# A change to a kernel

A Trainium2 kernel in Tile. Each change is traced through the code before it is run; then its result is given, and at the end why.

## The inputs

From the reference program:

~~~python
D_MODEL = 1024
BATCH = 1
SEQ = 2048
DEPTH = 1
DEC_BATCH = 1
DEC_SEQ = 2048
PAST_LEN = 128
HEAD_DIM = 64
N_HEADS = 8
N_KV_HEADS = 2
Q_PER_KV = N_HEADS // N_KV_HEADS
ATTN_WIDTH = N_HEADS * HEAD_DIM
KV_WIDTH = N_KV_HEADS * HEAD_DIM
N_FGROUPS = 8
FGROUP_DIM = 64
F_WIDTH = N_FGROUPS * FGROUP_DIM
MIX_WIDTH = ATTN_WIDTH + F_WIDTH
IN_WIDTH = ATTN_WIDTH + 2 * KV_WIDTH + ATTN_WIDTH + F_WIDTH + F_WIDTH
PLE_DIM = 256
GRID_W = 64
Q_BLOCK = 128
ROPE_THETA = 10000.0
EPS = 1e-6
kernel_name = "hybrid_gqa_fnet_encoder"
_drawn_inputs = setup_inputs
def setup_inputs(seed: int = 0) -> dict:
    key = jax.random.key(seed)
    ks = jax.random.split(key, 16)
    f32 = jnp.float32
    nrm = lambda k, shape, s: jax.random.normal(k, shape, f32) * s
    return {
        "x_prompt": nrm(ks[0], (BATCH, SEQ, D_MODEL), 1.0),
        "x_sample": nrm(ks[1], (DEC_BATCH, DEC_SEQ, D_MODEL), 1.0),
        "p_prompt": nrm(ks[2], (DEPTH, BATCH, SEQ, PLE_DIM), 1.0),
        "p_sample": nrm(ks[3], (DEPTH, DEC_BATCH, DEC_SEQ, PLE_DIM), 1.0),
        "g_norm": 1.0 + nrm(ks[4], (DEPTH, D_MODEL), 0.02),
        "w_in": nrm(ks[5], (DEPTH, D_MODEL, IN_WIDTH), D_MODEL ** -0.5),
        "g_q": 1.0 + nrm(ks[6], (DEPTH, HEAD_DIM), 0.02),
        "g_k": 1.0 + nrm(ks[7], (DEPTH, HEAD_DIM), 0.02),
        "w_fmix": nrm(ks[8], (DEPTH, N_FGROUPS, FGROUP_DIM, FGROUP_DIM), FGROUP_DIM ** -0.5),
        "w_out": nrm(ks[9], (DEPTH, MIX_WIDTH, D_MODEL), MIX_WIDTH ** -0.5),
        "g_ple": 1.0 + nrm(ks[10], (DEPTH, D_MODEL), 0.02),
        "w_ple_gate": nrm(ks[11], (DEPTH, D_MODEL, D_MODEL), D_MODEL ** -0.5),
        "w_ple": nrm(ks[12], (DEPTH, PLE_DIM, D_MODEL), PLE_DIM ** -0.5),
        "g_final": 1.0 + nrm(ks[13], (D_MODEL,), 0.02),
    }
def setup_inputs(seed=0):
    import zlib
    import numpy as np
    out = dict(_drawn_inputs(seed))
    spreads = {}
    factors = {'g_norm': 7.738,
     'g_q': 8.0,
     'g_k': 8.0,
     'g_ple': 64.0,
     'g_final': 7.503,
     'p_prompt': 2.987,
     'p_sample': 2.979,
     'w_ple_gate': 4.461,
     'w_ple': 2.982}
    for name, (base, spread) in spreads.items():
        noise = np.random.default_rng([zlib.crc32(name.encode()), seed]).standard_normal(out[name].shape)
        drawn = base * np.exp(spread * noise) if base else spread * noise
        out[name] = __import__('jax').numpy.asarray(drawn.astype(out[name].dtype))
    for name, factor in factors.items():
        out[name] = (out[name] * factor).astype(out[name].dtype)
    return out
~~~

## The kernel

This version passes the check below. Parts that the changes do not touch are left out, as marked.

~~~python
import math
from contextlib import ExitStack
import numpy as np
import concourse.bass as bass
import concourse.tile as tile
import concourse.bass_isa as bass_isa
from concourse import mybir
F32 = mybir.dt.float32
F16 = mybir.dt.float16
I32 = mybir.dt.int32
AF = mybir.ActivationFunctionType
ALU = mybir.AluOpType
AX = mybir.AxisListType
PSUM = bass.MemoryType.PSUM
SEQ = 2048
DM = 1024
NT = 16
HD = 64
EPS = 1e-6
U_SC = 2.0 ** 8
W_EXP = 14
QK_EXP = 9
V_SC = 2.0 ** -18
K_ONE = 2.0 ** 12
CAP = 5.0
FILL = 755.0
AHEAD = 13
PVG = 4
NBF = 5
NW = 16
AH = 2
FP = 2
RATE = 1.15
# ... lines 34 to 40 stand in the diff
ALL = {_E.PE, _E.Activation, _E.DVE, _E.Pool, _E.SP}
SPLIT3 = ((0, 0), (0, 1), (1, 0))
def token_order():
    p = np.arange(64)
    order = np.zeros((NT, 128), int)
    order[0, :64] = 16 * p
    order[8, :64] = 16 * p + 8
    for t in (0, 8):
        order[t, 64:] = (SEQ - order[t, :64]) % SEQ
    order[0, 64] = SEQ // 2
    p = np.arange(128)
    for t in range(1, 8):
        order[t] = 16 * (p // 16 + 8 * (p % 16)) + t
        order[t + 8] = SEQ - order[t]
    return order
def shape_constants():
    f = np.float32
    order = token_order()
    inv = (f(10000.0) ** (-np.arange(16, dtype=f) / f(16))).astype(f)
    row = np.repeat(np.arange(32, dtype=f), 64)
    col = np.tile(np.arange(64, dtype=f), 32)
    ar, ac = row[:, None] * inv, col[:, None] * inv
# ... lines 63 to 69 left out
    for v, t in enumerate((0, 8, 1)):
        r = (order[t] - t) // 16
        for g, ms in enumerate(groups):
            for i, m in enumerate(ms):
# ... lines 74 to 76 left out
    def spectrum(g, tok):
# ... lines 78 to 80 left out
        mm = 128 - m if conj else m
        i, slot = (0, 1) if mm == 64 else (groups[g].index(mm), 0)
        for t in range(NT):
# ... lines 84 to 87 left out
            re[(2 * i + slot) * 16 + t], im[(2 * i + slot) * 16 + t] = w.real, w.imag
            if mm not in (0, 64):
# ... lines 90 to 100 left out
    c2x = np.zeros((128, 128))
    c2x[:, 0] = (a - b) / 2
    c = np.arange(64)
    a = 2 * np.pi * (np.outer(c, c) % 64) / 64
    sc = 1.0 / math.sqrt(2048 * 64)
    m12 = np.stack([np.cos(a), np.sin(a)], 1) * sc
    m12 = np.concatenate([m12, m12], -1)
    ident = np.eye(128)
    return dict(
        c_rope=np.ascontiguousarray(rope),
        c_dft1=c1.astype(f),
        c_dft2=c2.reshape(8, 128, 256).astype(f),
        c_dft2x=c2x.astype(f),
        c_m12=np.ascontiguousarray(m12.astype(f)),
        c_ident=ident.astype(f),
    )
class Build:
    def __init__(self, ctx, tc, a, y):
        self.ctx, self.tc, self.nc = ctx, tc, tc.nc
        self.a, self.y = a, y
        nc = self.nc
# ... lines 122 to 128 stand in the diff
        self.ahead = iter(())
        self.nw2k = 10
        self.sc = {}
        d = lambda n, s, t: nc.dram_tensor(n, s, t, kind="Internal").ap()
        self.qTd = [d(f"qTd{s}", (NT, 128, 8, 128), F16) for s in range(2)]
        self.kTd = [d(f"kTd{s}", (2, 128, NT // 2, 3, 128), F16) for s in range(2)]
        self.vd = [d(f"vd{s}", (2, 128, NT, 64), F32) for s in range(2)]
        self.gd = [d(f"gd{s}", (128, NT, 512), F32) for s in range(2)]
        self.gfd = [d(f"gfd{s}", (NT, 128, 512), F32) for s in range(2)]
        self.fod = [d(f"fod{s}", (NT, 128, 512), F32) for s in range(2)]
        self.agd = [d(f"agd{s}", (2, 512, SEQ), F32) for s in range(2)]
        self.bdd = d("bdd", (128, 2, 4, 128), F32)
# ... lines 141 to 149 stand in the diff
            return [-1]
        tk = [None]
        def go():
            fn()
            tk[0] = self.nflush
        (self.d1 if first else self.dq).append(go)
        return tk
    def defer_slow(self, fn):
        if self.dq is None:
            fn()
            return [-1]
        tk = [None]
        def go():
            fn()
            tk[0] = self.nflush - 1
        self.slow.append(go)
        return tk
    def run_slow(self, n):
        for _ in range(min(n, len(self.slow))):
            self.slow.pop(0)()
    def flush1(self):
# ... lines 171 to 173 left out
    def flush(self):
        self.flush1()
        q, self.dq = self.dq, []
        for fn in q:
            fn()
        self.nflush += 1
    def after(self, ticket, more=0):
        while self.dq is not None and (ticket[0] is None or self.nflush <= ticket[0] + more):
            yield None
    def keep(self, name, shape, dt=F32):
        return self.const.tile(shape, dt, name=name, tag=name)
    def rsqrt(self, x, n, u="", e=None, st=None):
        st = st or self.st
        e = e or self.nc.vector
        tl = lambda m: st.tile([128, n], F32, name=f"rs{u}{n}_{m}", tag=f"rs{u}{n}_{m}", bufs=2)
        y, hx = tl("y"), tl("hx")
        e.tensor_scalar(out=y[:].bitcast(I32), in0=x.bitcast(I32), scalar1=-0.5, scalar2=float(0x5F3759DF),
                        op0=ALU.mult, op1=ALU.add)
        e.tensor_scalar(out=hx[:], in0=x, scalar1=-0.5, scalar2=None, op0=ALU.mult)
        for it in range(3):
# ... lines 194 to 198 left out
            if e is self.nc.vector:
                e.scalar_tensor_tensor(out=w[:], in0=t[:], scalar=c, in1=y[:], op0=ALU.add, op1=ALU.mult)
            else:
                e.tensor_scalar(out=t[:], in0=t[:], scalar1=c, scalar2=None, op0=ALU.add)
                e.tensor_tensor(out=w[:], in0=t[:], in1=y[:], op=ALU.mult)
            if it == 2:
                e.tensor_tensor(out=z[:], in0=y[:], in1=w[:], op=ALU.add)
            y = z
        return y
    def pow2(self, name, m, exp):
        nc, st = self.nc, self.st
        mm = st.tile([128, 1], F32, name="p2_mm")
        nc.gpsimd.partition_all_reduce(mm[:], m, 128, bass_isa.ReduceOp.max)
        return self.pow2_all(name, mm, exp)
    def pow2_all(self, name, mm, exp):
        nc, st = self.nc, self.st
        p = st.tile([128, 1], F32, name="p2_p")
        nc.vector.tensor_scalar(out=p[:], in0=mm[:], scalar1=1e-30, scalar2=None, op0=ALU.max)
# ... lines 217 to 220 left out
        nc.vector.tensor_scalar(out=s[:].bitcast(I32), in0=p[:].bitcast(I32), scalar1=-1,
                                scalar2=(254 + exp) << 23, op0=ALU.mult, op1=ALU.add)
# ... lines 223 to 232 left out
    def weights(self, blocks, stage, ahead):
        nc, st = self.nc, self.st
        sl = {}
        def load(i):
            if i < 8 * len(blocks):
                _, src, cols, _, _ = blocks[i // 8]
                sl[i] = stage(i % 8, cols)
                nc.sync.dma_start(sl[i], src[i % 8 * 128:(i % 8 + 1) * 128, :])
# ... lines 241 to 243 left out
        for b, (name, src, cols, g, dest) in enumerate(blocks):
            mx = st.tile([128, 8], F32, name="w_mx")
            for k in range(8):
                nc.vector.tensor_reduce(out=mx[:, k:k + 1], in_=sl[8 * b + k], op=ALU.max, axis=AX.X,
                                        apply_absolute_value=True)
                yield 0.0
            if g is not None:
                m2 = st.tile([128, 8], F32, name="w_m2")
                nc.vector.tensor_tensor(out=m2[:], in0=mx[:], in1=g[:], op=ALU.mult)
                mx = m2
            m1 = st.tile([128, 1], F32, name="w_m1")
            nc.vector.tensor_reduce(out=m1[:], in_=mx[:], op=ALU.max, axis=AX.X, apply_absolute_value=True)
            mm = st.tile([128, 1], F32, name="p2_mm")
            nc.gpsimd.partition_all_reduce(mm[:], m1[:], 128, bass_isa.ReduceOp.max)
            yield 0.0
            s, i = self.pow2_all("w_" + name, mm, W_EXP)
            self.sc[name] = i
            if g is not None:
                gs = st.tile([128, 8], F32, name="w_gs")
# ... lines 263 to 265 left out
            for k in range(8):
                w = sl.pop(8 * b + k)
                f = gs[:, k:k + 1] if g is not None else s[:]
                nc.scalar.activation(dest[:, 0, k, :], w, AF.Copy, scale=f)
# ... lines 270 to 274 left out
    def weight_far(self, name, src, cols, g, pool):
        nc, st = self.nc, self.st
        sl, ahead, nk = {}, AH, src.shape[0] // 128
        def load(j):
            if j < 2 * nk:
                sl[j] = pool.tile([128, 512], F32, name="w_st", tag="w2k", bufs=self.nw2k)
                nc.sync.dma_start(sl[j][:, :cols], src[j % nk * 128:(j % nk + 1) * 128, :])
# ... lines 282 to 284 left out
        mx = st.tile([128, 8], F32, name="w_mx")
        for k in range(nk):
            load(k + ahead)
            self.defer(lambda w=sl.pop(k), k=k: nc.vector.tensor_reduce(
                out=mx[:, k:k + 1], in_=w[:, :cols], op=ALU.max, axis=AX.X, apply_absolute_value=True))
            yield
        f = [None] * nk
        def scale():
            m = mx
            if g is not None:
                m = st.tile([128, 8], F32, name="w_m2")
                nc.vector.tensor_tensor(out=m[:], in0=mx[:], in1=g[:], op=ALU.mult)
            m1 = st.tile([128, 1], F32, name="w_m1")
            nc.vector.tensor_reduce(out=m1[:], in_=m[:, :nk], op=ALU.max, axis=AX.X, apply_absolute_value=True)
            s, self.sc[name] = self.pow2("w_" + name, m1[:], W_EXP)
            f[:] = [s[:]] * nk
            if g is not None:
                gs = st.tile([128, 8], F32, name="w_gs")
                nc.vector.tensor_scalar(out=gs[:], in0=g[:], scalar1=s[:], scalar2=None, op0=ALU.mult)
                f[:] = [gs[:, k:k + 1] for k in range(nk)]
        self.defer(scale)
        self.wd[name] = nc.dram_tensor("wd_" + name, (128, 2, nk, cols), F16, kind="Internal").ap()
        for _ in range(3):
            yield
        for k in range(nk):
            load(k + nk + ahead)
            w = sl.pop(k + nk)
            o = pool.tile([128, 2, 512], F16, name="w_o", tag="w2k", bufs=self.nw2k)
            nc.scalar.activation(o[:, 0, :cols], w[:, :cols], AF.Copy, scale=f[k])
            def low(k=k, w=w, o=o):
# ... lines 315 to 317 left out
            self.defer(low)
            yield
    def embed_rows(self, pool):
        nc, st = self.nc, self.st
        src = [self.a[n].rearrange("a o (t r) d -> r (a o t) d", t=NT) for n in ("p_prompt", "p_sample")]
        self.ptd = nc.dram_tensor("ptd", (2 * NT, 128, 4, 128), F16, kind="Internal").ap()
        self.pb = self.keep("pb", [128, 2 * NT])
        tl = {}
        def load(i):
            if i < NT:
                tl[i] = pool.tile([128, 2, 256], F32, name="p_in", tag="w2k", bufs=self.nw2k)
                j = 2 * i % NT
                nc.sync.dma_start(tl[i][:], src[2 * i // NT][:, j:j + 2, :])
# ... lines 331 to 334 left out
        for i in range(NT):
            load(i + 2)
            x, b = tl.pop(i), self.pb[:, 2 * i:2 * i + 2]
            nc.vector.tensor_reduce(out=b, in_=x[:], op=ALU.max, axis=AX.X, apply_absolute_value=True)
# ... lines 339 to 341 left out
            f = st.tile([128, 2], F32, name="p_f")
            nc.vector.tensor_scalar(out=f[:].bitcast(I32), in0=b.bitcast(I32), scalar1=-1,
                                    scalar2=(254 + W_EXP) << 23, op0=ALU.mult, op1=ALU.add)
            yield
            hl = pool.tile([128, 2, 2, 256], F16, name="p_hl", tag="w2k", bufs=self.nw2k)
            for t in range(2):
                nc.scalar.activation(hl[:, t, 0, :], x[:, t, :], AF.Copy, scale=f[:, t:t + 1])
# ... lines 349 to 359 left out
    def mm(self, ps, lhs, rhs, n=512, ks=8):
        i = 0
        for k in range(ks):
            for ia, ib in SPLIT3:
                self.nc.tensor.matmul(ps, lhs(ia, k), rhs(ib, k), start=(i == 0), stop=(i == 3 * ks - 1))
                i += 1
            if k + 1 < ks:
                yield 3 * n / 2400
        yield 3 * n / 2400
# ... lines 369 to 389 left out
    def setup2(self, tmp):
        nc, a, st = self.nc, self.a, self.st
        self.gqk = []
        for n in ("g_q", "g_k"):
            gb = self.gb[n]
            m = st.tile([128, 1], F32, name="g_m")
            nc.vector.tensor_reduce(out=m[:], in_=gb[:], op=ALU.max, axis=AX.X, apply_absolute_value=True)
            s, i = self.pow2_all(n, m, QK_EXP)
            self.sc[n] = i
# ... lines 399 to 405 left out
            self.gqk.append(t)
    def channel_map(self, pool):
        nc, a = self.nc, self.a
        tl = lambda n, *s: pool.tile(list(s), F32, name=n, tag="w2k", bufs=self.nw2k)
        m12, wf, bd = tl("m12", 64, 2, 128), tl("wfm", 64, 8, 64), [tl("bd", 128, 4, 128) for _ in range(2)]
# ... lines 411 to 414 left out
        for _ in range(4):
            yield
        for v in range(2):
            ps = self.bank()
# ... lines 419 to 424 left out
    def scales(self):
        st = self.st
        for n in ("q", "kv"):
            self.inv(n)
        for n in ("q", "kv"):
            t = self.mul1("sq_" + n, self.sc["inv_" + n][:], self.sc["inv_" + n][:])
            self.sc["ms_" + n] = self.scaled("ms_" + n, t[:], 1.0 / HD)
        t = self.mul1("qk_i", self.sc["g_q"][:], self.sc["g_k"][:])
        self.sc["s_scale"] = self.scaled("s_scale", t[:], HD ** -0.5)
        self.sc["s_nscale"] = self.scaled("s_nscale", t[:], -(HD ** -0.5))
    def inv(self, n):
        self.sc["inv_" + n] = self.scaled("inv_" + n, self.sc[n][:], 1.0 / U_SC)
    def scale_f(self):
        self.inv("f")
    def scale_gf(self):
        self.inv("gf")
        self.sc["h_gf"] = self.scaled("h_gf", self.sc["inv_gf"][:], 0.5)
    def scale_ga(self):
        self.inv("ga")
        self.sc["h_ga"] = self.scaled("h_ga", self.sc["inv_ga"][:], 0.5)
    def scale_a(self):
        t = self.mul1("va_i", self.sc["inv_kv"][:], self.sc["h_ga"][:])
        self.sc["a_bound"] = t
        self.sc["a_scale"] = self.scaled("a_scale", t[:], 1.0 / V_SC)
    def scales3(self):
        for n in ("pg0", "pg1"):
            self.sc["h_" + n] = self.scaled("h_" + n, self.sc[n][:], 0.5 / U_SC)
        for n in ("wp0", "wp1"):
            h = self.scaled("h_" + n, self.sc[n][:], 0.5 * 2.0 ** -W_EXP)
            self.sc["p_" + n] = self.keep("p_" + n, [128, 2 * NT])
            self.nc.vector.tensor_scalar(out=self.sc["p_" + n][:], in0=self.pb[:], scalar1=h[:], scalar2=None,
                                         op0=ALU.mult)
    def xrow(self, s, t):
        v = self.a["x_prompt" if s == 0 else "x_sample"]
        return v.rearrange("o (t r) d -> t (o r) d", t=NT)[t]
    def project(self, P, PU, W, early, wkv, wq, wga, bg, mid):
        nc, st = self.nc, self.st
        CH, NC = 2, NT // 2
# ... lines 463 to 466 left out
        X, SU, R, HL, U, Z, QN, T1, QS, VL, RT, PQ, PK, KD, KS = ({} for _ in range(15))
        stores, stores_next = [], []
        ok = lambda j: j is not None and 0 <= j < n
# ... lines 470 to 492 left out
        def newton(iq, iu, sq):
            ms = P.tile([128, 11 * CH], F32, name="n_ms", bufs=2)
            q, u = ms[:, :10 * CH].rearrange("p (t h) -> p t h", t=CH), ms[:, 10 * CH:]
            if sq is not None:
                ss = P.tile([128, CH, 10], F32, name="q_ss", bufs=2)
# ... lines 498 to 535 left out
        def mm_q(i, tt):
            PQ[i, tt] = self.bank()
            uc = U[i]
            self.drain(self.mm(PQ[i, tt][:], lambda b, k: uc[:, tt, b, k, :], lambda b, k: W["q"][:, b, k, :]))
        def mm_kv(i, tt):
            PK[i, tt] = self.bank()
            uc = U[i]
            self.drain(self.mm(PK[i, tt][:, :256], lambda b, k: uc[:, tt, b, k, :], lambda b, k: W["kv"][:, b, k, :],
                               256))
        def mm_tile(i, tt):
# ... lines 546 to 558 left out
            def late():
                nc.vector.tensor_reduce(out=self.vmax[s][:, t:t + 1], in_=pkv[:, 128:256], op=ALU.max, axis=AX.X,
                                        apply_absolute_value=True)
                stores_next.append(lambda: nc.sync.dma_start(
                    self.vd[s][:, :, t, :].rearrange("v p d -> p v d"), vs[:, tt]))
# ... lines 564 to 595 left out
        def hi_q(i):
            t1 = T1[i]
            qs = P.tile([128, CH, 8, 2, 64], F16, name="qs", bufs=1)
            ks = P.tile([128, 2, 3, CH, 64], F16, name="ks", bufs=1)
# ... lines 600 to 603 left out
        def lo_q(i):
            s, c = steps[i]
            t1 = T1.pop(i)
            qs, ks = QS.pop(i)
# ... lines 608 to 637 left out
        def append(i):
            sweeps.append(self.sweep_chunk(*steps[i], U.pop(i), P, self.WF))
# ... lines 640 to 650 left out
        def iteration(i):
# ... lines 652 to 692 left out
            if i == n + 3:
                self.drain(bg)
                self.drain(self.ahead)
# ... lines 696 to 698 left out
        both = lambda f, i: [f(i, tt) for tt in range(CH)]
# ... lines 700 to 705 left out
        for _ in range(3):
# ... lines 707 to 713 left out
        for _ in range(4):
# ... lines 715 to 717 left out
        for _ in range(5):
# ... lines 719 to 726 left out
        for _ in range(4):
# ... lines 728 to 766 left out
    def sweep_f(self, s, c, uc, pool, W):
        nc = self.nc
        CH = 2
# ... lines 770 to 792 left out
    def sweep_ga(self, s, c, uc, pool, W):
        nc = self.nc
        CH = 2
# ... lines 796 to 814 left out
    def fourier2(self, pool, hook):
# ... lines 816 to 845 left out
        def mix(t, fT, fx):
# ... lines 847 to 859 left out
            def both():
                for y in range(2):
                    nc.vector.tensor_tensor(out=fo[y][:], in0=ps[:], in1=fo[1][:],
                                            op=ALU.subtract if y else ALU.add)
                    nc.gpsimd.tensor_tensor(out=fo[y][:], in0=fo[y][:], in1=GF.pop((t, y))[:], op=ALU.mult)
            def fin():
                for y in range(2):
                    c = 2 * (t % 8) + y
                    nc.vector.tensor_reduce(out=self.fmax[t // 8][:, c:c + 1], in_=fo[y][:], op=ALU.max,
                                            axis=AX.X, apply_absolute_value=True)
                    tiles(nc.sync.dma_start, t, y, self.fod, fo[y], False)
            self.defer(both, True)
            self.tick = self.defer(lambda: self.defer(lambda: self.defer(lambda: self.defer(fin))))
# ... lines 873 to 878 left out
        while todo:
            todo.pop(0)()
        for _ in range(3):
            yield None
        prev = iter(())
        for t in range(16):
            if t == 10:
                yield from self.after(half, 3)
                yield "half"
            loads(t + FP)
            g, c = [G.pop((t, i)) for i in range(2)], C.pop(t)
            fT = pool.tile([128, 4, 2, 128], F32, name="fT", bufs=2)
            fx = None
            for i in range(2):
                ps = self.bank()
# ... lines 894 to 896 left out
                nc.scalar.activation(fT[:, :, :, 64 * i:64 * i + 64], ps[:].rearrange("p (r y d) -> p r y d", r=4, y=2),
                                     AF.Copy, scale=self.sc["h_gf"][:])
# ... lines 899 to 901 left out
                u = next(prev, None)
                if u is not None:
                    yield u
            if t % 8 == 0:
# ... lines 906 to 908 left out
                ps = self.bank()
# ... lines 910 to 912 left out
                nc.scalar.activation(fx[:], ps[:].rearrange("p (r d) -> p r d", r=4), AF.Copy,
                                     scale=self.sc["h_gf"][:])
                yield 0.86
            prev = mix(t, fT, fx)
        yield from prev
        yield from self.after(self.tick, 3)
    def unit_order(self):
        units = []
        for s in range(2):
            a, b = [[(s, kv, t) for t in range(NT)] for kv in range(2)]
            head, tail = (a[:LAG], []) if s else ([], b[NT - LAG:])
            a, b = a[len(head):], b[:NT - len(tail)]
            mix = sorted([((i + 0.5) / len(a), 0, x) for i, x in enumerate(a)] +
                         [((i + 0.5) / len(b) + 1e-3, 1, x) for i, x in enumerate(b)])
            units += head + [x for _, _, x in mix] + tail
        return units
    def attention(self, kvp):
        nc, st = self.nc, self.st
        units = self.unit_order()
        n = len(units)
        last = {units[u][:2]: u for u in range(n)}
# ... lines 934 to 944 left out
        def load_q(u):
# ... lines 946 to 949 left out
            for b, q in enumerate((q1, q2)):
# ... lines 951 to 953 left out
        def scores(u, j):
# ... lines 955 to 957 left out
            todo = [] if j else [(kone, MR.pop(u))]
# ... lines 959 to 961 left out
            for i, (w, q) in enumerate(todo):
                for e in range(2):
                    sl = slice(64 * e, 64 * e + 64)
                    nc.tensor.matmul(S[u][e][:], w[sl], q[sl].rearrange("p h q -> p (h q)"), start=j == i == 0,
                                     stop=i + 1 == len(todo), skip_group_check=True)
            for e in range(2):
                nc.scalar.activation(p[:, e, :], S[u][e][:], AF.Exp, scale=self.sc["s_scale"][:])
            if j == 1:
                ACC[u] = pool.tile([128, 2, 512], F32, name="acc", bufs=2)
                nc.gpsimd.tensor_tensor(out=ACC[u][:], in0=P[u, 0][:], in1=p[:], op=ALU.add)
            elif j > 1:
                nc.gpsimd.tensor_tensor(out=ACC[u][:], in0=ACC[u][:], in1=p[:], op=ALU.add)
            if j == 7:
                nc.gpsimd.tensor_tensor(out=ACC[u][:, 0, :], in0=ACC[u][:, 0, :], in1=ACC[u][:, 1, :], op=ALU.add)
                del Q[u], S[u]
                if u == last[s, kv]:
                    for b in range(2):
                        del kt[s, kv, b]
        def maxima(u, k, first=False):
            s, kv, t = units[u]
            h, half = k // 2, k % 2
            if first:
                ps = [self.psX.tile([128, 512], F32, name="ps_x")[:] for _ in range(2)]
# ... lines 985 to 987 left out
            for c in range(2):
                sl = slice(64 * c, 64 * c + 64)
                nc.tensor.matmul(ps[c], Q[u][0][sl, h, :], kt[s, kv, half][sl, :, 0, :], start=True, stop=True)
            if k == 0:
                MX[u] = st.tile([128, 4, 2, 2 if first else 1], F32, name="a_mx", tag=f"a_mx{int(first)}", bufs=2)
# ... lines 993 to 996 left out
            for c, x in enumerate(ps if first else [pm[:]]):
                nc.vector.reduce_max(MX[u][:, h, half, c:c + 1], x, axis=AX.X)
            if k < 7:
                return
            mx = MX.pop(u)
            m = st.tile([128, 4], F32, name="a_m4", bufs=2)
            nc.vector.tensor_reduce(out=m[:], in_=mx[:].rearrange("p h a b -> p h (a b)"), op=ALU.max, axis=AX.X)
            M4[u] = m
        def negate(u):
            m = M4.pop(u)
            nc.scalar.activation(nm[:].rearrange("p (e c) -> p e c", e=2)[:, :, 0:4],
                                 m[:].unsqueeze(1).to_broadcast([128, 2, 4]), AF.Copy, scale=-1.0 / K_ONE)
        def max_rows(u):
            ps = self.bank()
# ... lines 1011 to 1014 left out
        def pv(u, j0):
# ... lines 1016 to 1019 left out
            for j in range(j0, j0 + PVG):
                p = P.pop((u, j))
# ... lines 1022 to 1025 left out
            if j0 + PVG == 8:
                if u == last[s, kv]:
# ... lines 1028 to 1030 left out
        def gather(u):
            o = O.pop(u)
            tb = pool.tile([128, 2, 128], F32, name="tb", bufs=1)
            at = pool.tile([128, 2, 128], F32, name="at", bufs=2)
            AT[u] = at
            ov = o[:].rearrange("p (c e q) -> p e c q", e=2, q=128)
            for e in range(2):
                nc.scalar.activation(tb[64 * e:64 * e + 64], ov[64 - 64 * e:128 - 64 * e, e], AF.Copy,
                                     scale=self.sc["a_scale"][64 - 64 * e:128 - 64 * e, :])
            def add():
                for e in range(2):
                    sl = slice(64 * e, 64 * e + 64)
                    nc.vector.scalar_tensor_tensor(out=at[sl], in0=ov[sl, e], scalar=self.sc["a_scale"][sl, :],
                                                   in1=tb[sl], op0=ALU.mult, op1=ALU.add)
            self.defer(lambda: self.defer(add))
        def sums(u):
            s, kv, t = units[u]
            acc, at = ACC.pop(u), AT.pop(u)
            av = acc[:, 0, :].rearrange("p (c e q) -> p e c q", e=2, q=128)
            ps = self.bank()
# ... lines 1051 to 1055 left out
            def store():
                nc.sync.dma_start(self.agd[s][0, kv * 256:(kv + 1) * 256, t * 128:(t + 1) * 128].rearrange(
                    "(c p) q -> p c q", p=128), at[:])
                self.passed.add((s, kv, t))
            self.defer(store)
# ... lines 1061 to 1068 left out
        nc.gpsimd.tensor_tensor(out=own[:], in0=self.ident[:, 0:4], in1=self.ident[:, 64:68], op=ALU.add)
# ... lines 1070 to 1088 left out
        fresh = {last[0, kv]: kv for kv in range(2)}
        for g in range(8 * n + 7):
# ... lines 1091 to 1099 left out
            self.drain(lead(g))
# ... lines 1101 to 1108 left out
    def mix_max(self, s):
        nc, st = self.nc, self.st
        m = st.tile([128, 4], F32, name="mx4")
        nc.vector.tensor_reduce(out=m[:, 0:1], in_=self.tmax[s][:], op=ALU.max, axis=AX.X)
        nc.vector.tensor_reduce(out=m[:, 1:2], in_=self.vmax[s][:], op=ALU.max, axis=AX.X)
        nc.vector.tensor_reduce(out=m[:, 2:3], in_=self.fmax[s][:], op=ALU.max, axis=AX.X)
        mm = st.tile([128, 4], F32, name="mx4r")
        nc.gpsimd.partition_all_reduce(mm[:, 0:3], m[:, 0:3], 128, bass_isa.ReduceOp.max)
        return mm
    def mix_scale(self, s, mm):
        nc, st = self.nc, self.st
        b = st.tile([128, 1], F32, name="mxb")
        nc.vector.tensor_scalar(out=b[:], in0=mm[:, 0:1], scalar1=mm[:, 1:2], scalar2=self.sc["a_bound"][:],
                                op0=ALU.mult, op1=ALU.mult)
        nc.vector.tensor_tensor(out=b[:], in0=b[:], in1=mm[:, 2:3], op=ALU.max)
        sc, inv = self.pow2_all(f"mix{s}", b, W_EXP)
        iv = [self.mul1(f"mixo{s}{n}", inv[:], self.sc[f"wo{n}"][:]) for n in range(2)]
        return sc, iv
    def mix(self, s, out):
        sc = []
        yield from self.after(self.defer(lambda: sc.append(self.mix_max(s))), 1)
        yield from self.after(self.defer(lambda: out.append(self.mix_scale(s, sc[0]))))
    def outp(self, pool0, ow, open_pool):
        nc, st = self.nc, self.st
        N2 = 2 * NT
        yv = [self.y[s].rearrange("o (t r) d -> t (o r) d", t=NT) for s in range(2)]
        X, M, PT, HT, IN, TK, TM = ({} for _ in range(7))
        ok = lambda t: 0 <= t < N2
        def load(t):
            ag = pool0.tile([128, 3, 4, 128], F32, name="ag", bufs=1)
            IN[t] = ag
            d = self.agd[t // NT].rearrange("a (k p) c -> a p k c", p=128)[:, :, :, t % NT * 128:(t % NT + 1) * 128]
            return [
                lambda: nc.sync.dma_start(ag[:, 0], d[0]),
                lambda: nc.sync.dma_start(ag[:, 2], d[1]),
                lambda: nc.sync.dma_start(ag[:, 1].rearrange("p k q -> p (k q)"), self.fod[t // NT][t % NT]),
                *[lambda: None] * PAD,
                lambda: TM.update({t: self.defer(lambda: nc.gpsimd.tensor_tensor(
                    out=ag[:, 0], in0=ag[:, 0], in1=ag[:, 2], op=ALU.mult))}),
            ]
        def load_x(t):
            X[t] = pool.tile([128, DM], F32, name="h", bufs=4)
            nc.sync.dma_start(X[t][:], self.xrow(t // NT, t % NT))
        def split(t):
            ag = IN.pop(t)[:, 0:2].rearrange("p a k q -> p (a k) q")
            msc = mix[t // NT][0]
            mh = pool0.tile([128, 2, 8, 128], F16, name="mh", bufs=MB)
            fT = pool0.tile([128, 2, 4, 128], F16, name="mT", bufs=MB)
            M[t] = mh, fT
            nc.scalar.activation(mh[:, 0], ag, AF.Copy, scale=msc[:])
            turn = lambda b: nc.sync.dma_start_transpose(fT[:, b], mh[:, b, 4:8, :].rearrange("p k q -> p (k q)"))
            turn(0)
            def low():
                nc.vector.scalar_tensor_tensor(out=mh[:, 1], in0=ag, scalar=msc[:], in1=mh[:, 0],
                                               op0=ALU.mult, op1=ALU.subtract)
                turn(1)
            return self.defer_slow(low)
        def load_p(t):
# ... lines 1167 to 1195 stand in the diff
            else:
                sq = pool.tile([128, DM], F16, name="sq", bufs=1)[:]
            nc.scalar.activation(sq, X[t][:], AF.Square, accum_out=ss[:, u:u + 1])
        def norm(ss):
            ms = st.tile([128, 2], F32, name="h_ms")
            e = nc.vector if self.dq is None else nc.gpsimd
            e.tensor_scalar(out=ms[:], in0=ss[:], scalar1=1.0 / DM, scalar2=EPS, op0=ALU.mult, op1=ALU.add)
            r = self.rsqrt(ms[:], 2, "h", e)
            q = st.tile([128, 1], F32, name="h_r")
            e.tensor_scalar(out=q[:], in0=r[:, 0:1], scalar1=U_SC, scalar2=None, op0=ALU.mult)
            return q, r
        def out4(t, r):
            x = X.pop(t)
            def fin():
                last = t == N2 - 1
                for i in range(1 + last):
                    sl = slice(512 * i, 512 * i + 512 if last else DM)
                    nc.vector.scalar_tensor_tensor(out=x[:, sl], in0=x[:, sl], scalar=r[:, 1:2], in1=gfin[:, sl],
                                                   op0=ALU.mult, op1=ALU.mult)
                    (nc.sync if last else nc.gpsimd).dma_start(yv[t // NT][t % NT][:, sl], x[:, sl])
            return self.defer_slow(fin)
        def out2(t, q):
            hl = pool.tile([128, 2, DM], F16, name="h_hl", bufs=1)
            HT[t] = hT = pool.tile([128, 2, 8, 128], F16, name="hT", bufs=2)
            x = X[t]
            nc.scalar.activation(hl[:, 0, :], x[:], AF.Copy, scale=q[:])
            nc.sync.dma_start_transpose(hT[:, 0, :, :], hl[:, 0, :])
            def fin():
                nc.vector.scalar_tensor_tensor(out=hl[:, 1, :], in0=x[:], scalar=q[:], in1=hl[:, 0, :],
                                               op0=ALU.mult, op1=ALU.subtract)
                nc.sync.dma_start_transpose(hT[:, 1, :, :], hl[:, 1, :])
            return self.defer_slow(fin)
        def ready(t):
            while not self.passed.issuperset((t // NT, kv, t % NT) for kv in range(2)):
                yield None
        def prep(t):
            yield from ready(t)
            for f in load(t) + (list(later) if t == 1 else []):
                f()
                yield None
            if t == NT // 2:
                yield from self.mix(1, mix)
            yield from self.after(TM.pop(t), 1)
            while MB == 1 and t - 1 in M:
                yield None
# ... lines 1241 to 1248 stand in the diff
        first = load(0)
        for f in first[:-1]:
            f()
        yield from self.after([self.nflush], 3)
        first[-1]()
        yield from self.after(TM.pop(0), 2)
        yield from self.after(split(0), 1)
        yield "go"
# ... lines 1257 to 1306 stand in the diff
    def drain(self, g):
        for _ in g:
            pass
    def interleave(self, att, fill, total, steps):
        budget, done, n, live = 0.0, 0.0, float(steps), True
        self.dq = []
        for share in att:
            if n > 0:
                budget += max(total - done - budget, 0.0) / n * share
                n -= share
            budget = min(budget, CAP)
            while budget > 0 and live:
                try:
                    us = next(fill)
                except StopIteration:
                    live = False
                    break
                if us is None:
                    break
                budget -= us
                done += us
# ... lines 1328 to 1330 left out
        self.dq = None
    def run(self):
# ... lines 1333 to 1335 left out
        pool = lambda n, b=1, **k: tc.tile_pool(name=n, bufs=b, reuse_waits="tile", **k)
        w_stack = ExitStack()
        with pool("psA", 5, space=PSUM) as self.psX, pool("A", side="right") as A:
            with pool("A1", side="right") as A1:
                u_stack = ExitStack()
                AU = u_stack.enter_context(pool("AU", side="right"))
                def early():
# ... lines 1343 to 1345 left out
                    next(self.atts)
# ... lines 1347 to 1355 left out
                held = {}
                def places(tags, m):
                    def stage(k, cols):
                        if k % m == 0:
                            tag, n = tags[k // m]
                            held[tag, k // m] = A1.tile([128, m, cols], F32, name="w_" + tag, tag=tag, bufs=n)
                        t = held[tags[k // m][0], k // m]
                        if k % m == m - 1:
                            del held[tags[k // m][0], k // m]
# ... lines 1365 to 1380 left out
                def rest():
                    wf = self.weights([block(n, wtile(n)) for n in ("f", "gf")], stage, 8)
                    for g, scale in ((wf, self.scale_f), (wf, self.scale_gf), (wga, self.scale_ga)):
                        for x in g:
                            if x == "split":
                                scale()
# ... lines 1387 to 1390 left out
                    for n in range(2):
                        c = slice(n * 512, (n + 1) * 512)
                        yield from self.weight_far(f"wo{n}", a["w_out"][0][:, c], 512, None, A1)
                        yield from self.weight_far(f"pg{n}", a["w_ple_gate"][0][:, c], 512, self.gp, A1)
                        yield from self.weight_far(f"wp{n}", a["w_ple"][0][:, c], 512, None, A1)
# ... lines 1396 to 1400 left out
        self.psX = None
# ... lines 1402 to 1404 left out
        self.psS = att_stack.enter_context(pool("psS", 2, space=PSUM))
        self.psM = att_stack.enter_context(pool("psM", 1, space=PSUM))
        self.psO = att_stack.enter_context(pool("psO", 1, space=PSUM))
# ... lines 1408 to 1411 left out
        def fill():
            self.nw2k = NW
            C0 = fill_stack.enter_context(pool("C0", side="right"))
            with pool("B", side="right") as B:
                self.bd = B.tile([128, 2, 4, 128], F32, name="bd")
                nc.sync.dma_start(self.bd[:], self.bdd)
                ow = {}
                def wload(n, k, pool):
                    if k == 0:
                        w = pool.tile([128, 2, 8, 512], F16, name="w_" + n, tag="w16")
                        ow[n] = [w[:, b] for b in range(2)]
                    for b in range(2):
                        nc.sync.dma_start(ow[n][b][:, 2 * k:2 * k + 2, :], self.wd[n][:, b, 2 * k:2 * k + 2, :])
# ... lines 1425 to 1428 left out
                def hook(n=1):
                    calls.append(n)
                    for _ in range(n if n > 1 else len(calls) % 2):
                        if wl:
                            wl.pop(0)()
                out, go = iter(()), None
                for us in self.fourier2(B, hook):
                    if us == "half":
                        out = self.outp(C0, ow, lambda: fill_stack.enter_context(pool("C", side="right")))
                        continue
                    go = go or next(out, None)
                    yield us
                hook(16)
            while not go:
                yield None
                go = next(out)
# ... lines 1445 to 1450 left out
        with pool("psD", 5, space=PSUM) as self.psX:
            self.drain(f)
        fill_stack.close()
        w_stack.close()
    def out_consts(self, pool):
        nc, a = self.nc, self.a
        wp = [pool.tile([128, 2, 2, 512], F16, name=f"wp{n}") for n in range(2)]
        gfin = pool.tile([128, DM], F32, name="gfin")
        return (wp, gfin), [lambda n=n: nc.sync.dma_start(wp[n][:], self.wd[f"wp{n}"]) for n in range(2)] + [
# ... lines 1460 to 1491 left out
~~~

## The check

Each version is built for the chip and then run in the instruction-level simulator with its race detector on. The run must end, and the outputs must be finite and agree with the reference within bounds. A version can fail by a data race, a semaphore race, a deadlock, NaN or inf, wrong values, a read of memory that it has not written, or a refusal by the build. The simulator fills memory that was never written with NaN and refuses most reads of bytes that still belong to an earlier tile. Tile gives a tile its slot at its first write; tiles of one tag take their slots in the order in which the code first writes them, while other ready work may be reordered; a deadlock over slots is found when the kernel is built.

## Change 1, to the kernel above

~~~diff
--- before.py
+++ after.py
@@ -34,7 +34,6 @@
 FIRST, SLOW = 30, 0.85
 LAG = 3
 P32 = 7
-O4 = 6
 MB = 2
 PAD = 6
 _E = mybir.EngineType
@@ -122,7 +121,9 @@
         ep = ctx.enter_context
         self.const = ep(tc.tile_pool(name="const", bufs=1))
         self.st = ep(tc.tile_pool(name="st", bufs=2))
-        self.psF = ep(tc.tile_pool(name="psF", bufs=3, space=PSUM))
+        self.psF = ep(tc.tile_pool(name="psF", bufs=1, space=PSUM))
+        self.psG = ep(tc.tile_pool(name="psG", bufs=2, space=PSUM))
+        self.grouped = False
         self.psX, self.nx = None, 0
         self.dq, self.d1, self.nflush, self.bg = None, [], 0, iter(())
         self.slow, self.passed, self.step = [], set(), 0
@@ -141,9 +142,16 @@
         self.wd = {}
     def bank(self):
         self.nx += 1
-        if self.psX is not None and self.nx % 8 < 5:
-            return self.psX.tile([128, 512], F32, name="ps_x")
-        return self.psF.tile([128, 512], F32, name="ps_f")
+        if self.grouped:
+            p, n = (self.psF, "ps_f") if self.psX is None else (self.psG, "ps_g")
+        elif self.psX is not None and self.nx % 8 < 5:
+            p, n = self.psX, "ps_x"
+        else:
+            p, n = (self.psF, "ps_f") if self.nx % (8 if self.psX is not None else 3) % 5 == 2 else (self.psG, "ps_g")
+        return p.tile([128, 512], F32, name=n)
+    def group_bank(self):
+        p, n = (self.psX, "ps_x") if self.psX is not None else (self.psG, "ps_g")
+        return p.tile([128, 512], F32, name=n)
     def defer(self, fn, first=False):
         if self.dq is None:
             fn()
@@ -1167,29 +1175,64 @@
             PT[t] = pool.tile([128, 4, 128], F16, name="pT", bufs=2)
             nc.sync.dma_start(PT[t][:], self.ptd[t])
         def out1(t, n):
-            ps = self.bank()
             mh, fT = M[t]
-            yield from self.mm(ps[:], lambda b, k: mh[:, b, k, :] if k < 4 else fT[:, b, k - 4, :], lambda b, k: ow[f"wo{n}"][b][:, k, :])
-            x = X[t]
-            TK[t] = self.defer(lambda: nc.vector.scalar_tensor_tensor(
-                out=x[:, n * 512:(n + 1) * 512], in0=ps[:], scalar=mix[t // NT][1][n][:], in1=x[:, n * 512:(n + 1) * 512],
-                op0=ALU.mult, op1=ALU.add), True)
+            def fin(ps):
+                x = X[t]
+                nc.vector.scalar_tensor_tensor(
+                    out=x[:, n * 512:(n + 1) * 512], in0=ps[:], scalar=mix[t // NT][1][n][:],
+                    in1=x[:, n * 512:(n + 1) * 512], op0=ALU.mult, op1=ALU.add)
+                return 0.0
+            return (lambda b, k: mh[:, b, k, :] if k < 4 else fT[:, b, k - 4, :],
+                    lambda b, k: ow[f"wo{n}"][b][:, k, :], fin)
         def out3(t, n):
-            sl = slice(n * 512, (n + 1) * 512)
-            ps = self.bank()
-            yield from self.mm(ps[:], lambda b, k: HT[t][:, b, k, :], lambda b, k: ow[f"pg{n}"][b][:, k, :])
-            th = pool.tile([128, 512], F32, name="th", bufs=1)
-            nc.scalar.activation(th[:], ps[:], AF.Tanh, scale=self.sc[f"h_pg{n}"][:])
-            pp = self.bank()
-            for _ in self.mm(pp[:], lambda b, k: PT[t][:, 2 * b + k, :], lambda b, k: wp[n][:, b, k, :], ks=2):
-                pass
-            x, h = X[t], self.sc[f"p_wp{n}"][:, t:t + 1]
-            def fin():
-                nc.vector.scalar_tensor_tensor(out=pp[:], in0=th[:], scalar=1.0, in1=pp[:], op0=ALU.add, op1=ALU.mult)
-                nc.vector.scalar_tensor_tensor(out=x[:, sl], in0=pp[:], scalar=h, in1=x[:, sl],
-                                               op0=ALU.mult, op1=ALU.add)
-            TK[t] = self.defer(fin)
-            yield 1.28
+            hT = HT[t]
+            def fin(ps):
+                sl = slice(n * 512, (n + 1) * 512)
+                th = pool.tile([128, 512], F32, name="th", bufs=1)
+                nc.scalar.activation(th[:], ps[:], AF.Tanh, scale=self.sc[f"h_pg{n}"][:])
+                pp = self.bank()
+                self.drain(self.mm(pp[:], lambda b, k: PT[t][:, 2 * b + k, :], lambda b, k: wp[n][:, b, k, :], ks=2))
+                x, h = X[t], self.sc[f"p_wp{n}"][:, t:t + 1]
+                def last():
+                    nc.vector.scalar_tensor_tensor(out=pp[:], in0=th[:], scalar=1.0, in1=pp[:], op0=ALU.add,
+                                                   op1=ALU.mult)
+                    nc.vector.scalar_tensor_tensor(out=x[:, sl], in0=pp[:], scalar=h, in1=x[:, sl],
+                                                   op0=ALU.mult, op1=ALU.add)
+                TK[t] = self.defer(last)
+                return 1.48
+            return (lambda b, k: hT[:, b, k, :], lambda b, k: ow[f"pg{n}"][b][:, k, :], fin)
+        def slot(up):
+            low = held.pop() if held else None
+            if low is not None and (low[4] or self.psX is not None):
+                j = st.tile([128, 1], F32, name="seen")
+                nc.vector.tensor_copy(j[:], low[0][:, 0:1])
+            if up is not None and self.psX is None:
+                up = (self.group_bank(), *up, not started)
+                started.append(True)
+                held.append(up)
+                yield from halves(up, low)
+            else:
+                if low is not None:
+                    yield from halves(None, low)
+                if up is not None:
+                    ps = self.group_bank()
+                    yield from self.mm(ps[:], up[0], up[1])
+                    yield up[2](ps)
+        def halves(up, low):
+            i = 0
+            for k in range(8):
+                for ia, ib in SPLIT3:
+                    for g, sl, a, z in ((up, slice(0, 64), i == 0, False), (low, slice(64, 128), False, i == 23)):
+                        if g is not None:
+                            nc.tensor.matmul(g[0][:], g[1](ia, k)[sl], g[2](ib, k)[sl], start=a, stop=z,
+                                             skip_group_check=True)
+                    i += 1
+                    if i in (8, 16):
+                        yield 1.728
+            n = self.nflush
+            yield 1.728 + (low[3](low[0]) if low is not None else 0.0)
+            if self.dq is not None and self.nflush == n:
+                yield None
         def square(t, u, ss):
             if u == 0:
                 sq = pool.tile([128, 2, DM], F16, name="h_hl", bufs=1)[:, 0, :]
@@ -1241,8 +1284,38 @@
             tm.append(split(t))
         def along(g, pr):
             for us in g:
-                next(pr, None)
+                for _ in range(3 if us else 0):
+                    next(pr, None)
+                poll()
                 yield us
+        def poll():
+            while due and (self.dq is None or self.nflush >= due[0][0]):
+                due.pop(0)[1]()
+        def wait(d, t):
+            while t not in d:
+                yield None
+                poll()
+            yield from self.after(d.pop(t))
+        def middle(t):
+            ss = st.tile([128, 2], F32, name="h_ss")
+            if not (ok(t) and ok(t - 2)):
+                nc.gpsimd.memset(ss[:], 1.0)
+            if ok(t - 2):
+                yield from self.after(TK[t - 2])
+                square(t - 2, 1, ss)
+                PT.pop(t - 2)
+                HT.pop(t - 2)
+            if ok(t):
+                square(t, 0, ss)
+            q, r = norm(ss)
+            def late():
+                if ok(t):
+                    tk[t] = out2(t, q)
+                if ok(t - 2):
+                    t4[t - 2] = out4(t - 2, r)
+            due.append((self.nflush + 4, late))
+            if self.dq is None:
+                poll()
         mix = []
         yield from self.mix(0, mix)
         yield from ready(0)
@@ -1257,50 +1330,29 @@
         pool = open_pool()
         (wp, gfin), later = self.out_consts(pool)
         load_x(0)
-        t4, tm = [-1], []
+        held, started, due, tm, tk, t4 = [], [], [], [], {}, {}
+        self.grouped = True
         for t in range(N2 + 2):
-            ss = st.tile([128, 2], F32, name="h_ss")
-            if not (ok(t) and ok(t - 2)):
-                nc.gpsimd.memset(ss[:], 1.0)
             pr = prep(t + 1) if ok(t + 1) else iter(())
             if ok(t):
-                yield from along(out1(t, 0), pr)
-            if ok(t - 2):
-                yield from self.after(tf)
-                square(t - 2, 1, ss)
-            if ok(t):
-                yield from along(out1(t, 1), pr)
+                yield from along(slot(out1(t, 0)), pr)
+                if t == 1:
+                    yield from middle(0)
+                yield from along(slot(out1(t, 1)), pr)
+                load_p(t)
                 M.pop(t)
             if ok(t - 1):
-                yield from self.after(tk)
-            if ok(t):
-                load_p(t)
+                yield from wait(tk, t - 1)
+                yield from along(slot(out3(t - 1, 0)), pr)
+            elif t:
+                yield from along(slot(None), pr)
+            if t:
+                yield from middle(t)
             if ok(t - 1):
-                yield from along(out3(t - 1, 0), pr)
-            if ok(t):
-                yield from self.after(TK[t])
-                square(t, 0, ss)
-            q, r = norm(ss)
-            t3, tn, o4 = t4, [self.nflush], ok(t - 2)
-            for i, us in enumerate(along(out3(t - 1, 1), pr) if ok(t - 1) else [0.0] * 8):
-                if o4 and i >= O4 and (self.dq is None or self.nflush > tn[0] + 3):
-                    t4, o4 = out4(t - 2, r), False
-                yield us
-            if self.dq is not None and ok(t - 1):
-                yield from self.after(tn, 3)
-            if o4:
-                t4 = out4(t - 2, r)
-            if ok(t - 1):
-                PT.pop(t - 1)
-                HT.pop(t - 1)
-                tf = TK[t - 1]
-            if t == 0:
-                for _ in range(4):
-                    yield None
-            if ok(t):
-                tk = out2(t, q)
+                yield from along(slot(out3(t - 1, 1)), pr)
             if ok(t + 1):
-                yield from self.after(t3)
+                if ok(t - 3):
+                    yield from wait(t4, t - 3)
                 load_x(t + 1)
                 yield from pr
                 yield from self.after(tm.pop())
~~~

### Trace

1. The hunks in order.
- `O4` is removed.
- `psF` drops from 3 banks to 1; new `psG` has 2; new flag `grouped`.
- `bank()` picks among `ps_x`, `ps_f`, `ps_g`; new `group_bank()`.
- `out1` and `out3` now return (lhs, rhs, fin); new `slot` and `halves` split each K=128 group into an upper half (partitions 0:64) and a lower half (64:128) issued one slot later; new tile `seen`; `out1`'s fin is no longer deferred and no longer sets `TK`.
- `along` advances `pr` three times per yield; new `poll`, `wait`, `middle`; `out2` and `out4` move into `late`.
- The main loop is reordered; `held, started, due, tm, tk, t4` are created.

2. PSUM total. Before: `psF` 3 + `psA` 5 = 8. After: 1 + 2 + 5 = 8. In attention 3 + `psS` 2 + `psM` 2 + `psO` 1, lines 1408 to 1411 left out; the first term is still 3, so the total is unchanged.

3. `bank()` ungrouped. With `psX` set, nx % 8 in 5, 6, 7 gives % 5 = 0, 1, 2: `ps_g`, `ps_g`, `ps_f`. With `psX` None, nx % 3 = 2 gives `ps_f`, else `ps_g`. Any three consecutive calls still cover three banks. Once `grouped` is set during attention, `bank()` returns only `ps_f`, one slot, shared by `max_rows`, `sums` and `pp`. Each holder's reads are issued at once or at the next flush. `halves` adds `yield None` when `self.nflush == n`, so a flush separates two fins and `last` is issued before the next `pp` and `th` are written. The readers of the `sums` and `max_rows` banks are left out (1011 to 1014, 1051 to 1055).

4. Slot order by hand, A = `out1`, B = `out3`. t=0: A(0,0) upper; then A(0,1) upper with A(0,0) lower and fin; `if t:` skips `middle`. t=1: A(1,0) upper with A(0,1) lower and fin; `middle(0)`; A(1,1); `wait(tk, 0)`; B(0,0) upper with A(1,1) lower and fin; `middle(1)`; B(0,1) upper with B(0,0) fin. t=2: A(2,0) with B(0,1) lower and fin. At most two `ps_g` tiles are live, matching bufs=2. The new upper group takes the bank of the group whose fin was issued at the end of the previous slot.

5. Accumulation flags. Upper matmuls have `start` at i == 0 only; the output covers 128 partitions and 512 columns, one whole bank. Lower matmuls never start. Between the halves no other group starts in that bank, because the tile stays live. The written-bits stay set and the 24 lower products add to the 24 upper ones: the sum equals the old K=128 sum. `skip_group_check=True` is given on these matmuls. Operand slices `[sl]` cut dim 0 of both operands at 0 or 64, a legal row tile start.

6. Can two row tiles write one bank at once? The Trainium skill, PSUM — Partial Sum Buffer, states that different row tiles writing one bank at the same time collide, and software must order them. Within a slot upper and lower go to different banks, so pairs are safe. The danger is at slot boundaries: group g's upper writes (rows 0:64) in slot s against its lower writes (rows 64:128) in slot s+1. Queue order alone is not enough across row tiles.

7. Middle trip. Slot s+1 issues upper(g+1, start) first, then lower(g). Upper(g+1) reuses the bank of g-1, so it waits for fin(g-1) on VectorE or ScalarE, which waits for the last lower(g-1) matmul. That matmul is issued after upper(g) i=23 in slot s. The Trainium skill, TensorE: Matmul & The Clock Gate, states matmuls start and finish in program order. So upper(g) is complete before upper(g+1) starts, and lower(g) follows it in the queue. A semaphore chain orders the two halves.

8. First trip. Slot 0 has no lower half, so that chain is missing for A(0,0). `up = (..., not started)` makes `low[4]` True, and `tensor_copy(j[:], low[0][:, 0:1])` reads the bank between halves: the copy waits for the upper writes, the lower writes wait for the copy. Column 0 is written on all 128 partitions by the upper half; the hardware allows a synchronised read of a partial sum. For A(0,1), slot 2's upper A(1,0) reuses A(0,0)'s bank and the chain of step 7 holds.

9. Slots with no upper partner while `psX` is None. `slot(None)` runs at t=33 (`ok(32)` false). At t=32, `ok(31)` holds, so B(31,0) and B(31,1) run. If attention were still running, lower B(31,1) would come with no upper and no `seen`. With `FILL = 755.0` against 128 slots of about 5.2 µs plus Fourier work, and with `ready(31)` needing the last attention stores, t=33 falls in the `psD` drain, where `self.psX is not None` issues `seen` for the one held group. After that `held` stays empty and groups use full `self.mm` on `ps_x`, `pp` on `ps_g`.

10. `TK` lookups. `middle(t)` reads `TK[t-2]`. `TK[0]` is last set by B(0,1)'s fin, run in slot A(2,0), before `middle(2)`. For t=33, B(31,1)'s fin runs in its own slot at t=32, before `middle(33)`. `PT.pop(t-2)` follows the last `PT[t]` use in that fin. `square(t, 0)` follows A(t,1)'s fin, issued undeferred in slot B(t-1,0); for t=0, `middle(0)` comes after slot A(1,0).

11. Slot counts. `mh`, `mT` (MB=2): M[t] is read until A(t,1) lower in trip t; `split(t+1)` takes the other slot; `split(t+2)` runs in trip t+1. `pT` bufs=2: `load_p(t)` comes after slot A(t,0), which issues the last reader of PT[t-2]. `hT` bufs=2: `out2(t)` fires after `middle(t)`; HT[t-2] finished in slot A(t,0). `h` bufs=4: `load_x(t+1)` reuses X[t-3], after `wait(t4, t-3)`. `h_hl` bufs=1: `square(t+1, 0)` follows `wait(tk, t)`. At t=1: `wait(tk, 0)` precedes `middle(1)`. `h_ss`, `h_r`, `rs` bufs=2: `late(t)` is issued before `middle(t+1)` by `wait(tk, t)`; for t=32, 33 `dq` is None and `poll` runs at once.

12. Names. `held`, `tm`, `tk`, `t4` are bound before the loop that first calls `slot`, `prep`, `poll`. `fin` binds `X[t]` late; X[t] is popped only in `out4` two trips later. `t4[t-3]` is set by `late(t-1)`, already run by `wait(tk, t-1)`. `wp`, `gfin` load in `prep(1)`, completed in trip 0. `up[2](ps)` and `low[3](low[0])` index the right tuples.

13. Weighing. No certain fault appears in the printed lines. The riskiest new access is the lower-half write into a bank whose upper half came from another row tile; it is closed by the `seen` copy on the first and last held groups and by the fin-to-start chain of step 7 elsewhere. Next is the single `ps_f` slot shared with attention, closed for `pp` by the `nflush == n` yield, with attention's readers unprinted. The version is expected to pass.

Verdict before the run: it passes the check (chance of passing: 66 in 100).

### Result

The version passed the check.

## Why change 1 passed

A near version failed with a data race:

~~~text
PsumBankConflict: PSUM bank conflict (core 0): PE WRITE(ps_g_10387) and the earlier PE WRITE(ps_g_10387) both use PSUM bank 2, partitions 0-31, and nothing orders them: the earlier instruction is PE instruction #10579 and engine PE is only synchronized with PE instructions through #10531. PSUM collision: two Tensor Engine matmuls from different row tiles (stationary operands at SBUF partitions 0 and 64, tiling mode 64x128) write the same PSUM bank quadrant (partitions 0-127 and 0-127) without ordering. The PE array runs different row tiles of one tiling mode concurrently; on trn2 this is NRT error 1004 (PSUM_COLLISION) at 4 or more fp32 columns per matmul and silently wrong sums at 1-2 colum [cut]
~~~

From that version to this one:

~~~diff
--- before.py
+++ after.py
@@ -35,5 +35,4 @@
 LAG = 3
 P32 = 7
-O4 = 6
 MB = 2
 PAD = 6
@@ -1205,7 +1204,20 @@
         def slot(up):
             low = held.pop() if held else None
-            if up is not None:
-                up = (self.group_bank(), *up)
+            if low is not None and (low[4] or self.psX is not None):
+                j = st.tile([128, 1], F32, name="seen")
+                nc.vector.tensor_copy(j[:], low[0][:, 0:1])
+            if up is not None and self.psX is None:
+                up = (self.group_bank(), *up, not started)
+                started.append(True)
                 held.append(up)
+                yield from halves(up, low)
+            else:
+                if low is not None:
+                    yield from halves(None, low)
+                if up is not None:
+                    ps = self.group_bank()
+                    yield from self.mm(ps[:], up[0], up[1])
+                    yield up[2](ps)
+        def halves(up, low):
             i = 0
             for k in range(8):
@@ -1319,5 +1331,5 @@
         (wp, gfin), later = self.out_consts(pool)
         load_x(0)
-        held, due, tm, tk, t4 = [], [], [], {}, {}
+        held, started, due, tm, tk, t4 = [], [], [], [], {}, {}
         self.grouped = True
         for t in range(N2 + 2):
~~~

The rule stands in the Trainium skill, PSUM — Partial Sum Buffer, and in the message: TensorE writes from different row tiles into one bank need ordering from software. `halves` writes a group's bank from `slice(0, 64)` in one slot and from `slice(64, 128)` in the next.

In a middle slot the new upper group takes the `ps_g` bank of the group finished one slot earlier. Its first matmul waits for that group's `fin`, which waited on a matmul issued after the held group's last upper write.

That chain is missing for the first group, where the second `ps_g` slot is likely free, and once `group_bank()` draws from the five `ps_x` banks. The near version had nothing there. Its message names two PE writes to `ps_g_10387` from partitions 0 and 64, with PE synchronized only through #10531 against #10579. This is likely the first group; the message does not name it.

This version flags that group with `not started`, and `nc.vector.tensor_copy(j[:], low[0][:, 0:1])` reads the bank between the halves, so the lower writes wait through VectorE. With `self.psX is not None` the same copy covers the group still held, and later groups use the unsplit `self.mm`. That tail in the near version: not run. On the chip: not run.

The trace in hindsight. Steps 7 and 8 decided it; the near message fits step 8's gap.

Step 1 is false in "advances `pr` three times per yield": `range(3 if us else 0)` advances it only at a yield of a nonzero cost, and not at all at `None` or 0.0. Step 11 is false for t=0 in "M[t] is read until A(t,1) lower in trip t": by step 4, A(0,1)'s lower half runs in trip 1, beside A(1,0). `split(2)` still follows it, because `prep(2)` first steps through the ten entries of `load(2)` and that slot advances it at most nine times.

Step 12 is too firm in "X[t] is popped only in `out4` two trips later": `late` waits for `self.nflush + 4`, so during attention the pop can come as late as a `poll()` three trips later, by `wait(tk, ...)`. Its "`wp`, `gfin` load in `prep(1)`" rests partly on left-out lines.

Step 9 rested on a timing guess, step 2 and the `ps_f` part of step 3 on left-out lines. The pass settles these for the simulated schedule: the banks fit, `ps_f` did not deadlock, and no lower half ran unordered at `slot(None)`.

To carry over. When a change splits one accumulation group into row tiles that write the same PSUM bank in different slots, find the cross-engine wait between the halves separately for the first group, a middle group and the group held when the bank pool changes. A wait that comes from reusing the bank of the group finished one slot earlier is absent where another free bank is taken instead.
